# A change to a kernel

A Trainium2 kernel in raw Bass for eight cores. Each change is traced through the code before it is run; then its result is given, and at the end why.

## The inputs

From the reference program:

~~~python
D_MODEL = 1024
BATCH = 1
SEQ = 1024
DEPTH = 1
CHUNK = 64
PLE_DIM = 256
EPS = 1e-6
A_HEADS = 8
A_HEAD_DIM = 64
A_WIDTH = A_HEADS * A_HEAD_DIM
A_LOOKBACK = 8
A_BAND = A_LOOKBACK + 1
REL_CLIP = 128
N_REL = 2 * REL_CLIP + 1
B_HEADS = 4
B_KEY_DIM = 128
B_VAL_DIM = 128
B_QK_WIDTH = B_HEADS * B_KEY_DIM
B_V_WIDTH = B_HEADS * B_VAL_DIM
CONV_WIDTH = 4
B_CONV_CH = 2 * B_QK_WIDTH + B_V_WIDTH
D_FF = ((8 * D_MODEL // 3 + 255) // 256) * 256
N_BRANCH = 2
SPLIT_A = 3 * A_WIDTH
SPLIT_CONV = SPLIT_A + B_CONV_CH
SPLIT_Z = SPLIT_CONV + B_V_WIDTH
SPLIT_BETA = SPLIT_Z + B_HEADS
SPLIT_DECAY = SPLIT_BETA + B_HEADS
D_IN = SPLIT_DECAY + N_BRANCH * D_MODEL
kernel_name = "hybrid_chunked_attn_gated_deltanet_block"
_drawn_inputs = setup_inputs
def setup_inputs(seed: int = 0) -> dict:
    key = jax.random.key(seed)
    ks = jax.random.split(key, 24)
    f32 = jnp.float32
    def nrm(k, shape, scale):
        return jax.random.normal(k, shape, f32) * scale
    def gain(k, shape):
        return 1.0 + 0.1 * jax.random.normal(k, shape, f32)
    x = jax.random.normal(ks[0], (BATCH, SEQ, D_MODEL), f32)
    p = jax.random.normal(ks[1], (DEPTH, BATCH, SEQ, PLE_DIM), f32)
    g_mix = gain(ks[2], (DEPTH, D_MODEL))
    w_in = nrm(ks[3], (DEPTH, D_MODEL, D_IN), D_MODEL ** -0.5)
    conv_w = nrm(ks[4], (DEPTH, CONV_WIDTH, B_CONV_CH), CONV_WIDTH ** -0.5)
    a_log = jnp.log(jax.random.uniform(ks[5], (DEPTH, B_HEADS), f32, 1.0, 16.0))
    dt = jnp.exp(jax.random.uniform(ks[6], (DEPTH, B_HEADS), f32,
                                    np.log(1e-3), np.log(1e-1)))
    dt_bias = dt + jnp.log(-jnp.expm1(-dt))
    rel_bias = nrm(ks[7], (DEPTH, A_HEADS, N_REL), 0.1)
    w_onorm = gain(ks[8], (DEPTH, B_VAL_DIM))
    w_branch_a = nrm(ks[9], (DEPTH, A_WIDTH, D_MODEL), A_WIDTH ** -0.5)
    w_branch_b = nrm(ks[10], (DEPTH, B_V_WIDTH, D_MODEL), B_V_WIDTH ** -0.5)
    w_out = nrm(ks[11], (DEPTH, D_MODEL, D_MODEL), D_MODEL ** -0.5)
    g_ffn = gain(ks[12], (DEPTH, D_MODEL))
    w_gate_up = nrm(ks[13], (DEPTH, D_MODEL, 2 * D_FF), D_MODEL ** -0.5)
    w_down = nrm(ks[14], (DEPTH, D_FF, D_MODEL), D_FF ** -0.5)
    g_ple = gain(ks[15], (DEPTH, D_MODEL))
    w_ple_gate = nrm(ks[16], (DEPTH, D_MODEL, D_MODEL), D_MODEL ** -0.5)
    w_ple_proj = nrm(ks[17], (DEPTH, PLE_DIM, D_MODEL), PLE_DIM ** -0.5)
    g_final = gain(ks[18], (D_MODEL,))
    return {"x": x, "p": p, "g_mix": g_mix, "w_in": w_in, "conv_w": conv_w,
            "a_log": a_log, "dt_bias": dt_bias, "rel_bias": rel_bias, "w_onorm": w_onorm,
            "w_branch_a": w_branch_a, "w_branch_b": w_branch_b, "w_out": w_out,
            "g_ffn": g_ffn, "w_gate_up": w_gate_up, "w_down": w_down,
            "g_ple": g_ple, "w_ple_gate": w_ple_gate, "w_ple_proj": w_ple_proj,
            "g_final": g_final}
def setup_inputs(seed=0):
    import zlib
    import numpy as np
    out = dict(_drawn_inputs(seed))
    spreads = {}
    factors = {'rel_bias': 8.0, 'g_ple': 3.601}
    for name, (base, spread) in spreads.items():
        noise = np.random.default_rng([zlib.crc32(name.encode()), seed]).standard_normal(out[name].shape)
        drawn = base * np.exp(spread * noise) if base else spread * noise
        out[name] = __import__('jax').numpy.asarray(drawn.astype(out[name].dtype))
    for name, factor in factors.items():
        out[name] = (out[name] * factor).astype(out[name].dtype)
    return out
~~~

## The kernel

This version passes the check below. Parts that the changes do not touch are left out, as marked.

~~~python
import numpy as np
import concourse.bass as bass
from concourse import mybir
from contextlib import ExitStack
CORES, P, D = 8, 128, 1024
S = 1024
KT = D // P
HALF = KT // 2
TILES = S // P
OWN = S - P
A_HEADS, A_DIM, LOOKBACK, REL_CLIP, CHUNK = 8, 64, 8, 128, 64
PAIRS = A_HEADS // 2
# ... lines 13 to 18 stand in the diff
Q_COLS = P + 4
SUB = 32
ROUNDS = TILES // 2
# ... lines 22 to 27 left out
C_IDENT, C_ONES, C_CUM, C_MASK, C_ONORM, C_FOLD = 0, P, 2 * P, 3 * P, 4 * P, 5 * P
# ... lines 29 to 35 left out
THIRDS = ((0, OLD), (OLD, OLD + HALFW), (OLD + HALFW, S))
class Job:
    def __init__(self, kind, pieces, tokens=None, feature=None):
        self.kind, self.pieces, self.tokens, self.feature = kind, pieces, tokens, feature
        self.width = BANK if tokens is None else tokens[1] - tokens[0]
OWN_ORDER = (("conv_q", 0), ("key", 0), ("conv_q", 1), ("key", 1), ("query", 0), ("conv_q", 2), ("key", 2), ("query", 1),
             ("conv_q", 3), ("key", 3), ("query", 2), ("query", 3))
def early_jobs():
    jobs, n = [], 0
    def held(kind, feature, spans):
        nonlocal n
        for span in spans:
            jobs.append(Job(kind, [(n, k, k) for k in range(KT)], span, feature))
        n += 1
    for f in range(B_HEADS, FEATS):
# ... lines 51 to 58 stand in the diff
        else:
            held(kind, f, THIRDS[1:] if kind == "key" else ((OWN, S),))
# ... lines 61 to 64 left out
JOBS, N_EARLY = early_jobs()
Z_JOB = next(j for j, job in enumerate(JOBS) if job.kind == "z")
FIRST_MID = JOBS[Z_JOB].pieces[0][0]
def late_jobs(first):
    jobs, order, n = {}, [], first
# ... lines 70 to 75 left out
        for part in range(2):
# ... lines 77 to 93 left out
LATE, LATE_ORDER, N_BLOCKS = late_jobs(N_EARLY)
FIRST_LATE = LATE[("out", 0)].pieces[0][0]
# ... lines 96 to 102 stand in the diff
_last_use = {job_of(name).pieces[i][0]: (name, i) for name, i in _order}
for _name, _i in _order:
# ... lines 105 to 110 left out
        BLOCK_MARK[_b] = _count
    if _ends_job:
        JOB_MARK[_name] = _count
EARLY_RAW, WIDE_RAW, EARLY_W, MID_W, LATE_W = 2, 1 + TILES, 3, 4, 5
OLD_W = EARLY_W + MID_W + LATE_W
FIRST_OLD = 2 * B_HEADS
def raw_slot(n):
    return n % EARLY_RAW if n < N_WIDE else (n - N_WIDE + EARLY_RAW) % (EARLY_RAW + WIDE_RAW)
def w_slot(n):
# ... lines 120 to 126 stand in the diff
    turn = (n - FIRST_LATE) % (EARLY_W + LATE_W)
    if turn < LATE_W:
        return EARLY_W + MID_W + turn
    return (w_slot(FIRST_LATE - EARLY_W) + turn - LATE_W) % EARLY_W
# ... lines 131 to 133 left out
def weights_before(n):
    last = before(w_slot, n)[0]
# ... lines 136 to 140 left out
    if last is None and n >= FIRST_MID:
        return max(job.pieces[-1][0] for job in JOBS if job.kind in ("key", "value"))
# ... lines 143 to 148 stand in the diff
        n += 1
    return n
FIRST_JOBS = 3
ATTENTION_SLOTS = A_HEADS + 2
# ... lines 153 to 159 stand in the diff
    gates = [(j, i) for j in range(Z_JOB + 1, len(JOBS)) for i in range(KT)]
    steps += [gates[n:n + HALF] for n in range(0, 2 * KT, HALF)]
    gates = gates[2 * KT:]
# ... lines 163 to 166 left out
PIECES = steps_of_pieces()
ATTENTION0 = len(PIECES) - ATTENTION_SLOTS
ENDED = [[j for j, i in pieces if i == KT - 1] for pieces in PIECES]
_begun = [max((JOBS[j].pieces[i][0] for j, i in pieces), default=0) for pieces in PIECES]
BEGUN = [max(_begun[:n + 1]) for n in range(len(PIECES))]
CONV_JOBS = [j for j, job in enumerate(JOBS) if job.kind == "conv"]
# ... lines 173 to 190 stand in the diff
    def put(step, name, n=0):
        at.setdefault(step, []).append((name, n))
    put(1, "cols")
# ... lines 194 to 199 stand in the diff
    put(2, "silu", B_HEADS)
# ... lines 201 to 206 stand in the diff
        put(step + 3, "diag", h)
# ... lines 208 to 215 stand in the diff
        for k in range(begun, begun + count):
            put(step, "solve", k)
        begun += count
# ... lines 219 to 234 stand in the diff
        if t:
            put(c0 + 3 * t, "ks", t)
        put(c0 + 3 * t + 1, "tr", t)
        put(c0 + 3 * t + 2, "ds", t)
    last = c0 + 3 * (TILES - 1)
# ... lines 240 to 242 left out
    for n, step in enumerate((c0 + 10, c0 + 16, last + 2, last + 2)):
        put(step, "bias", n)
# ... lines 245 to 252 stand in the diff
WIDE_STEP = ATTENTION0 - 7
WEIGHTS_BY = []
for _step in range(len(PIECES)):
# ... lines 256 to 261 stand in the diff
    def freed(n):
        if n < N_WIDE:
# ... lines 264 to 266 left out
    first = N_WIDE + WIDE_RAW
    return sorted(range(EARLY_RAW, first), key=lambda n: (freed(n), n)) + list(range(first, N_BLOCKS))
RAW_ORDER = raw_order()
def hybrid_block(nc, x_t, x_own, p_t, blocks, consts_d, params_d, gains_d, bias_d, out_d, gc_rows):
    f32, f32r = mybir.dt.float32, mybir.dt.float32r
    ALU, ACT, AX = mybir.AluOpType, mybir.ActivationFunctionType, mybir.AxisListType
    ctx = ExitStack()
    with ctx:
        BASE, K = 16512, 1024
        PAD = CONV - 1
        def at(name, shape, dt, offset):
            return nc.alloc_sbuf_tensor_at(name, shape, dt, offset=BASE + int(offset) + (64 if offset >= 104 * K else 0))
        h_old = [at(f"h_old{n}", [P, KT, OLD], f32r, 12 * K * n) for n in range(2)]
        h_new = at("h_new", [P, 2, KT, WINDOW], f32r, 24 * K)
# ... lines 281 to 286 left out
        first_ones = at("first_ones", [P, P], f32, 152 * K)
        gc_t = at("gc_t", [MATS, P], f32, 153 * K)
# ... lines 289 to 295 stand in the diff
        qa = at("qa", [P, PAIRS, P], f32, 18 * K)
        qb = at("qb", [P, B_HEADS, P], f32, 20 * K)
        gcb = [at(f"gcb{n}", [P, TILES, P], f32, (114 + 4 * n) * K) for n in range(2)]
        dec7 = at("dec7", [P, B_HEADS, P], f32, 122 * K)
        squared = at("squared", [P, TILES, P], f32, 124 * K)
# ... lines 301 to 307 stand in the diff
        TTc = at("TTc", [P, MATS, SUB], f32, 203 * K)
        ROUND = 2 * B_HEADS
# ... lines 310 to 352 left out
        rstd_tok, neg_own = tiny("rstd_tok", 40), tiny("neg_own", 8)
# ... lines 354 to 370 left out
        def w_columns(n, a, part):
            w = w_part(n, a)
            return w[:, part, :] if EARLY_W <= w_slot(n) < EARLY_W + MID_W else w[:, part * BANK:(part + 1) * BANK]
# ... lines 374 to 376 left out
        ident = consts[:, C_IDENT:C_IDENT + P]
# ... lines 378 to 384 left out
        pair_a = ctx.enter_context(nc.psum_tensor("pair_a", [P, 2 * BANK], f32))
        one2 = ctx.enter_context(nc.psum_tensor("one2", [P, 2 * BANK], f32))
# ... lines 387 to 393 stand in the diff
            return bank.rearrange("p (m i) -> p m i", i=n)
        tok_ps, kk_ps = by_head(one2[:, :]), by_head(pair_b[:, :])
        turn_ps, state_ps = by_head(one[0]), by_head(one[1])
# ... lines 397 to 403 stand in the diff
            return [sem(n) for n in names.split()]
        params_loaded, consts_loaded, own_loaded, p_loaded, out_stored = sems(
            "params_loaded consts_loaded own_loaded p_loaded out_stored")
        x_loaded = [sem(f"x_loaded{k}") for k in range(KT)]
# ... lines 408 to 411 left out
        hi_made, lo_made, multiplied, emptied_dve, emptied_act = sems(
            "hi_made lo_made multiplied emptied_dve emptied_act")
        h_hi_made, h_lo_made, sq_act, sq_added, sum_ready, rstd_made, rows_made, cols_ready, cols_read = sems(
            "h_hi_made h_lo_made sq_act sq_added sum_ready rstd_made rows_made cols_ready cols_read")
        wg_zeroed, wg_hi, wg_made, g8_ready = sems("wg_zeroed wg_hi wg_made g8_ready")
# ... lines 417 to 432 stand in the diff
            "x_made x_sq xg_made hT_ready hT_hi hT_lo rstdx_made")
        sil_made, hid_made, hidT_ready, hidT_hi, hidT_lo, p_hi, p_lo, sig_made, out_act, out_dve, merge_read, gate_made, z_made = sems(
            "sil_made hid_made hidT_ready hidT_hi hidT_lo p_hi p_lo sig_made out_act out_dve merge_read gate_made z_made")
        def lo_wait(eng, n):
            eng.wait_ge(lo_made, n + 1)
# ... lines 438 to 444 stand in the diff
            nc.vector.tensor_tensor(w_part(n, 1), raw_block(n), w_part(n, 0).bitcast(f32), ALU.subtract).then_inc(lo_made, 1)
        class Ahead:
# ... lines 447 to 452 left out
        def bank_of(j):
            return banks[bank_number(j)]
        def job_done(eng, name):
            eng.wait_ge(multiplied, JOB_MARK[name])
        def emptied(eng, j):
            eng.wait_ge(emptied_act if EMPTIED_BY_ACT[j] else emptied_dve, EMPTIED[j])
# ... lines 459 to 462 left out
        def tile_of(t):
            return slice(t * P, (t + 1) * P)
        def window(tokens):
            return slice(tokens[0] - OLD, tokens[1] - OLD)
        def half_of(c):
            return slice(c * BANK, (c + 1) * BANK)
        def col(a, t, h):
            return a[:, t * B_HEADS + h:t * B_HEADS + h + 1]
        def cols(a, t):
            return a[:, t * B_HEADS:(t + 1) * B_HEADS].unsqueeze(2).to_broadcast([P, B_HEADS, P])
        def of_head(a, h):
            return a[:, :].rearrange("p (t h) -> p h t", h=B_HEADS)[:, h, :]
        def mats(r):
            return slice(ROUND * r, ROUND * (r + 1))
        def quarter(n):
            return slice(SUB * n, SUB * (n + 1))
        def tap(f, w):
            return params[:, P_CONV + CONV * f + w:P_CONV + CONV * f + w + 1]
        def moved(buf, s):
            return buf[:, PAD - s:PAD - s + S].rearrange("p (t i) -> p t i", i=P)
# ... lines 483 to 512 left out
        def _(pool):
# ... lines 514 to 517 left out
            for step in range(ATTENTION0):
                for name, n in STAGES[step]:
# ... lines 520 to 524 left out
                    if name == "kk":
                        pool.wait_ge(gcb_loaded[n % 2], 16 * (n // 2 + 1))
                        g.tensor_tensor(gcb[n % 2][:, :, :], gcb[n % 2][:, :, :],
                                        decay_mask.unsqueeze(1).to_broadcast([P, TILES, P]), ALU.add).then_inc(dtmp_made, 1)
                    if name == "diag":
                        pool.wait_ge(aT_made, n + 1)
# ... lines 531 to 537 stand in the diff
                            pool.wait_ge(tt_made, 1)
                            for T in T64:
# ... lines 540 to 552 left out
        def _(act):
# ... lines 554 to 585 left out
            A(rstd[:, :], rstd[:, :], ACT.Exp, scale=-0.5).then_inc(rstd_made, 1)
            def silu(f):
                act.wait_ge(conv_made, CONV_FEATURES.index(f) + 1)
                table("silu_and_others")
                dst = kvb[:, :, f, :] if f < FEATS else qb[:, f - FEATS, :]
                A(dst, dst, ACT.Silu).then_inc(silu_made, 1)
            def empty(j):
# ... lines 593 to 602 stand in the diff
                    A(z_unit[:, :], bank_of(j), ACT.Exp, scale=neg_own[:, 0:1]).then_inc(emptied_act, 1)
                else:
                    A(gate_sb[:, half_of(c - 1)], bank_of(j), ACT.Copy, scale=rstd_tok[:, 32:33]
                      ).then_inc(emptied_act, 1)
            def ended_before(step):
                if step:
# ... lines 609 to 618 stand in the diff
                    if name == "decay":
                        log_exp()
# ... lines 621 to 627 left out
                    if name == "cum":
                        log_exp()
                        act.wait_ge(gc_ready, 1)
                        A(gc_sb[:, :], one[1][:, 0:MATS], ACT.Copy).then_inc(gc_read, 1)
                        A(neg_gc[:, :], one[1][:, 0:MATS], ACT.Copy, scale=-1.0)
                        A(gam[:, :], one[1][:, 0:MATS], ACT.Exp).then_inc(gc_read, 1)
                        A(g_end[:, :], one[1][:, MATS:2 * MATS], ACT.Exp).then_inc(gc_read, 1)
                    if name == "gc":
                        act.wait_ge(gct_ready, 1)
                        A(gc_t[:, :], pair_b[0:MATS, 0:P], ACT.Copy).then_inc(gct_made, 1)
                        act.wait_ge(gct_made, 1)
                        act.dma_start(gc_rows, gc_t[:, :]).then_inc(gc_stored, 16)
                        log_exp()
                        act.wait_ge(gdiff_made, 1)
# ... lines 642 to 651 stand in the diff
                        A(of_head(rinv, n), of_head(ln_ss, n), ACT.Exp, scale=0.5).then_inc(r_made, 1)
                    if name == "prep":
                        log_exp()
                        act.wait_ge(dtmp_made, n + 1)
                        act.wait_ge(cb_made, n + 1)
                        own = TILES - 1
                        A(dec7[:, n, :], gcb[n % 2][:, own, :], ACT.Exp, bias=col(neg_gc, own, n))
# ... lines 659 to 664 stand in the diff
                        A(Ns32[quarter(3), :, :], n32_ps[1][quarter(3), :, :], ACT.Copy, scale=-1.0).then_inc(ns32_made, 1)
                    if name == "u32":
# ... lines 667 to 671 left out
                    if name == "n64":
                        act.wait_ge(n64_ready, n + 1)
                        A(Ns64[UPPER, :, :], n64_ps[UPPER, :, :], ACT.Copy, scale=-1.0).then_inc(ns64_made, 1)
# ... lines 675 to 688 stand in the diff
                            last = A(kvb[:, n, h, :], turn_ps[:, h, :], ACT.Copy, scale=col(rinv, n, h))
                        last.then_inc(vtok_made, 1)
# ... lines 691 to 708 left out
                    if name == "bias":
                        act.wait_ge(tr_ready, (3, 5, TILES, TILES)[n])
                        if n == A_HEADS // 2 - 1:
                            act.wait_ge(ds_ready, TILES - 1)
                        two = slice(2 * n, 2 * n + 2)
                        act.dma_start(bias[:, two, :], bias_d[:, two, :]).then_inc(bias_loaded[n], 16)
                    if name == "osum":
# ... lines 716 to 720 left out
                        A(ro[:, :], ln_o[:, :], ACT.Exp, scale=-0.5).then_inc(o_inv_made, 1)
                ahead.to(weights_by(step))
# ... lines 723 to 729 stand in the diff
                if u < A_HEADS:
                    act.wait_ge(max_made, u + 1)
                    if u >= 2:
                        act.wait_ge(prT_ready, u - 1)
                    A(pr[u % 2][:, :], sc[u % 2][:, :], ACT.Exp, bias=nmax[:, u % 2:u % 2 + 1],
                      accum_out=row_sum[:, u % 4:u % 4 + 1]).then_inc(pr_made, 1)
                if u == A_HEADS - 1:
                    act.wait_ge(yT_ready, 1)
                    A(yT[1][0][:, :, :], by_head(pair_a[:, half_of(1)]), ACT.Copy).then_inc(yT_hi, 1)
                if 1 <= u <= A_HEADS:
                    act.wait_ge(prT_ready, u)
                    if u >= 3:
                        act.wait_ge(oa_ready, u - 2)
# ... lines 743 to 833 left out
        def _(dve):
            V = nc.vector
            TTs, STT, TS = V.tensor_tensor, V.scalar_tensor_tensor, V.tensor_scalar
# ... lines 837 to 860 left out
                    add_squares(k - 3)
            ahead.to(EARLY_W - 1)
# ... lines 863 to 872 stand in the diff
                dve.drain()
                last = TS(dst, src[:, Q_COLS - P:], tap(f, CONV - 1), None, ALU.mult)
# ... lines 875 to 878 left out
            def empty(j):
                job, f = JOBS[j], JOBS[j].feature
                job_done(dve, j)
                src, norm = bank_of(j)[:, :job.width], rstd[:, job.tokens[0]:job.tokens[1]]
                if job.kind == "conv":
                    buf = convin[f % 2]
                    TTs(buf[:, PAD + job.tokens[0]:PAD + job.tokens[1]], src, norm, ALU.mult).then_inc(emptied_dve, 1)
                elif job.kind == "key":
                    TTs(ka[:, f, window(job.tokens)], src, norm, ALU.mult).then_inc(emptied_dve, 1)
                else:
                    more = bank_of(j)[:, job.width:2 * job.width]
                    if job.kind == "conv_q":
                        f -= FEATS
                        dst = cq[:, :]
                    else:
                        dst = qa[:, f, :]
                    V.tensor_copy(dst, more)
                    dve.drain()
                    TTs(dst, src, dst, ALU.add).then_inc(emptied_dve, 1)
                    dve.drain()
                    last = TTs(dst, dst, norm, ALU.mult)
                    if job.kind == "conv_q":
                        taps_of_query(qb[:, f, :], dst, FEATS + f).then_inc(conv_made, 1)
# ... lines 902 to 921 left out
            for step in range(ATTENTION0):
                if step < RECURSION0:
                    ahead.to(weights_by(step - 1))
                for name, n in STAGES[step]:
# ... lines 926 to 938 left out
                    if name == "taps":
                        taps(convin[n % 2], n).then_inc(conv_made, 1)
                    if name == "rates":
# ... lines 942 to 948 left out
                        STT(g4, g4, -1.0, per_head, ALU.mult, ALU.mult).then_inc(g_made, 1)
                    if name == "ends":
                        dve.wait_ge(gc_read, 3)
                        TTs(gdiff[:, :], one[1][:, MATS:2 * MATS], gc_sb[:, :], ALU.subtract).then_inc(gdiff_made, 1)
# ... lines 953 to 964 stand in the diff
                    if name == "prep":
                        dve.wait_ge(dec_made, n + 1)
                        dve.wait_ge(kk_ready, n + 1)
# ... lines 968 to 986 stand in the diff
                        V.transpose(Tc[:, :, :].rearrange("p m j -> p j m"), Y[:, :, :].rearrange("p i j -> p j i")
                                    ).then_inc(inv_made, 1)
                    if name == "ks":
                        dve.wait_ge(ks_ready, n)
                        dve.wait_ge(vtok_made, n + 1)
# ... lines 992 to 1135 left out
        def _(pe):
            mm, tr = nc.tensor.matmul, nc.tensor.transpose
            PASSES = ((0, 0), (0, 1), (1, 0))
            def marked(last, name, i):
                if (name, i) in MARKED:
                    last.then_inc(multiplied, 1)
            FIRST_LO = PASSES[1:]
            def piece(j, i, passes=PASSES):
                job = JOBS[j]
                n, part, k = job.pieces[i]
                first, end = i == 0, i == len(job.pieces) - 1
                if first or job.pieces[i - 1][0] != n:
# ... lines 1148 to 1156 stand in the diff
                    both = bank_of(j)[:, :2 * job.width].rearrange("p (a n) -> p a n", a=2)
                    if not first:
# ... lines 1159 to 1168 left out
            def gates(k, a):
                first, end = k + a == 0, k == KT - 1 and a == 1
# ... lines 1171 to 1198 left out
            def key(t):
                return lambda h: kvb[:, t, B_HEADS + h, :]
            last_query = max(j for j, job in enumerate(JOBS) if job.kind == "query")
# ... lines 1202 to 1208 stand in the diff
                rows = slice(A_DIM * (h % 2), A_DIM * (h % 2 + 1))
                for a, e in ((0, BANK), (BANK, WINDOW)):
                    last = mm(pair_a[:, a:e], qa[rows, h // 2, :], ka[rows, h // 2, a:e], start=True, stop=True)
                last.then_inc(sc_ready, 1)
            for step in range(ATTENTION0):
                for place, (name, n) in enumerate(STAGES[step]):
# ... lines 1215 to 1229 left out
                    if name == "tok":
# ... lines 1231 to 1239 left out
                        last.then_inc(tok_ready, 1)
                    if name == "kk":
                        if n:
                            pe.wait_ge(aT_made, n)
# ... lines 1244 to 1248 left out
                        last.then_inc(kk_ready, 1)
                    if name == "n32":
                        pe.wait_ge(inv_made, 1)
# ... lines 1252 to 1258 stand in the diff
                                last = mm(n32_ps[half][b, m, :], aT_all[a, ROUND * n + m, b], Tc[a, ROUND * n + m, :],
                                          start=True, stop=True)
# ... lines 1261 to 1272 left out
                    if name == "n64":
# ... lines 1274 to 1277 left out
                        else:
                            pe.wait_ge(aT_made, B_HEADS)
# ... lines 1280 to 1283 left out
                    if name == "u64":
                        pe.wait_ge(ns64_made, n + 1)
                        if n:
                            pe.wait_ge(tt_final, n)
                        for m in range(ROUND):
# ... lines 1289 to 1313 stand in the diff
                    if name == "tr":
                        pe.wait_ge(tt_final, n // 2 + 1)
                        if n:
                            pe.wait_ge(R_made, n)
# ... lines 1318 to 1323 stand in the diff
                        if n < TILES - 1:
                            heads(state_ps, lambda h: kdec_all[:, h, n, :], lambda h: w_[:, h, :], ds_ready)
# ... lines 1326 to 1328 left out
                    if name == "kq":
                        pe.wait_ge(silu_made, len(CONV_FEATURES))
# ... lines 1331 to 1343 left out
            def stream(name, x, out, start=0, end=None, begins=True, ends=True):
                pieces = LATE[name].pieces
                for i in range(len(pieces))[start:end]:
                    n, part, k = pieces[i]
# ... lines 1348 to 1460 left out
def held(w):
    k, n = w.shape[0] // P, w.shape[1] // P
    return w.reshape(k, P, n, P).transpose(2, 1, 0, 3).reshape(n, P, k * P)
def streamed(w):
    k, n = w.shape[0] // (2 * P), w.shape[1] // BANK
    return w.reshape(k, 2, P, n, BANK).transpose(3, 0, 2, 1, 4).reshape(n, k, P, 2 * BANK)
def kernel(**inputs):
    import concourse.bacc as bacc
    from concourse.bass_utils import run_bass_kernel_spmd
    a = {k: np.asarray(v) for k, v in inputs.items()}
# ... lines 1471 to 1477 stand in the diff
    o += 4 * qkv
    w_gates8 = w_in[:, o:o + 8].reshape(KT, P, 8).transpose(1, 0, 2).reshape(P, 8 * KT)
    gates = streamed(w_in[:, o + 8:o + 8 + 2 * D])
# ... lines 1481 to 1487 stand in the diff
        parts += [down[name[2], name[1]] if name[0] == "down" else late[name[0]][name[1], start // 2:end // 2]]
    blocks = np.concatenate([x.reshape(-1, P, 2 * BANK) for x in parts]).astype(f, copy=False)
# ... lines 1490 to 1494 left out
    taps = a["conv_w"][0].reshape(CONV, 3, B_HEADS, P)[:, [2, 1, 0]].reshape(CONV, 12, P)
# ... lines 1496 to 1509 left out
    for c in range(CORES):
        own = slice(c * P, (c + 1) * P)
        tokens = np.zeros((S, D), f)
# ... lines 1513 to 1520 left out
    aps = [nc.dram_tensor(n, v.shape, mybir.dt.float32, kind="ExternalInput").ap() for n, v in maps[0].items()]
    aps.append(nc.dram_tensor("out", (P, D), mybir.dt.float32, kind="ExternalOutput").ap())
    aps.append(nc.dram_tensor("gc_rows", (TILES * B_HEADS, P), mybir.dt.float32, kind="Internal").ap())
# ... lines 1524 to 1526 left out
~~~

## The check

Each version is built for the chip and then run in the instruction-level simulator with its race detector on. The run must end, and the outputs must be finite and agree with the reference within bounds. A version can fail by a data race, a semaphore race, a deadlock, NaN or inf, wrong values, a read of memory that it has not written, or a refusal by the build. The simulator fills memory that was never written with NaN and refuses most reads of bytes that still belong to an earlier tile.

## Change 1, to the kernel above

~~~diff
--- before.py
+++ after.py
@@ -13,6 +13,7 @@
 WINDOW = 5 * P
 OLD = S - WINDOW
 HALFW = WINDOW // 2
+VALUE_TILES = WINDOW // P
 BANK = 512
 B_HEADS, B_DIM, CONV = 4, 128, 4
 FEATS = 2 * B_HEADS
@@ -51,8 +52,9 @@
         held("conv", f, THIRDS)
     for f in range(B_HEADS):
         held("conv", f, THIRDS)
-    for f in range(PAIRS):
-        held("value", f, THIRDS[1:])
+    for t in range(VALUE_TILES):
+        jobs.append(Job("value", [(n + k // 2, k % 2, k) for k in range(KT)], None, t))
+    n += KT // 2
     for kind, f in OWN_ORDER:
         if kind == "conv_q":
             held(kind, FEATS + f, ((S - Q_COLS, S),))
@@ -96,7 +98,10 @@
 N_WIDE = FIRST_MID
 JOB_MARK, BLOCK_MARK, MARKED = {}, {}, set()
 _count = 0
-_order = [(j, i) for j in range(len(JOBS)) for i in range(KT)]
+VALUE_JOBS = [j for j, job in enumerate(JOBS) if job.kind == "value"]
+_order = [(j, i) for j in range(VALUE_JOBS[0]) for i in range(KT)]
+_order += [(j, i) for i in range(KT) for j in VALUE_JOBS]
+_order += [(j, i) for j in range(VALUE_JOBS[-1] + 1, len(JOBS)) for i in range(KT)]
 _order += [(name, i) for name, start, end in LATE_ORDER for i in range(start, end)]
 def job_of(name):
     return LATE[name] if isinstance(name, tuple) else JOBS[name]
@@ -120,7 +125,7 @@
     if n < FIRST_OLD:
         return n % EARLY_W
     if n < FIRST_MID:
-        return (2, 0, 1, OLD_W)[(n - FIRST_OLD) % (EARLY_W + 1)]
+        return (2, 0, OLD_W, 1)[(n - FIRST_OLD) % (EARLY_W + 1)]
     if n < FIRST_LATE:
         turn = (n - FIRST_MID) % (MID_W + EARLY_W)
         return EARLY_W + turn if turn < MID_W else (turn - MID_W + 2) % EARLY_W
@@ -143,6 +148,10 @@
     return last
 RAW_BEFORE = [before(raw_slot, n) for n in range(N_BLOCKS)]
 W_BEFORE = [weights_before(n) for n in range(N_BLOCKS)]
+LAST_OLD = max(j for j, job in enumerate(JOBS) if job.tokens is not None and job.tokens[0] < OLD)
+FIRST_IN_OLD = next(n for n in range(N_BLOCKS) if w_slot(n) == OLD_W)
+def mark_before(n):
+    return JOB_MARK[LAST_OLD] if n == FIRST_IN_OLD else BLOCK_MARK[W_BEFORE[n]]
 def makeable(b):
     n = 0
     while n + 1 < N_BLOCKS and (W_BEFORE[n + 1] is None or W_BEFORE[n + 1] <= b):
@@ -153,7 +162,11 @@
 def steps_of_pieces():
     steps = []
     for j in range(FIRST_JOBS, Z_JOB + 1):
-        if JOBS[j].kind in ("value", "key", "z"):
+        if JOBS[j].kind == "value":
+            if j == VALUE_JOBS[0]:
+                for i in range(KT):
+                    steps += [[(v, i) for v in VALUE_JOBS[:2]], [(v, i) for v in VALUE_JOBS[2:]]]
+        elif JOBS[j].kind in ("key", "z"):
             steps += [[(j, i) for i in range(HALF)], [(j, i) for i in range(HALF, KT)]]
         else:
             steps.append([(j, i) for i in range(KT)])
@@ -173,18 +186,21 @@
 LAST_THIRD = {JOBS[j].feature: n for n, j in enumerate(CONV_JOBS) if JOBS[j].tokens[1] == S}
 CONV_FEATURES = [JOBS[j].feature for j, job in enumerate(JOBS)
                  if job.kind == "conv_q" or job.kind == "conv" and job.tokens[1] == S]
-FOUR_BANKS = max(j for j, job in enumerate(JOBS) if job.kind == "value") - 1
 def bank_number(j):
-    return j % 4 if j < FOUR_BANKS else (j - FOUR_BANKS) % 2
+    if j <= VALUE_JOBS[-1]:
+        return (0, 4, 5, 6, 1)[JOBS[j].feature] if j in VALUE_JOBS else j % 4
+    return (j - VALUE_JOBS[-1] - 1) % 2
 ON_BANK_BEFORE = [max((m for m in range(j) if bank_number(m) == bank_number(j)), default=None) for j in range(len(JOBS))]
 EMPTIED_BY_ACT = [job.kind in ("value", "z", "gate") for job in JOBS]
 EMPTIED = [sum(1 for m in range(j + 1) if EMPTIED_BY_ACT[m] == EMPTIED_BY_ACT[j]) for j in range(len(JOBS))]
 def end_of(j):
     return next((n for n, js in enumerate(ENDED) if j in js), -1)
-HEAD_STEPS = (4, 8, 12, 15)
-INVERSE0 = 17
-SOLVES_AT = {19: 1, 20: 2, 22: 2, 23: 2, 24: 2, 25: 2, 26: 2, 27: 2, 28: 2, 29: 2, 30: 2, 31: 2, 32: 2, 33: 3, 34: 2}
-LEVELS0 = max(SOLVES_AT) + 3
+HEAD_STEPS = (4, 6, 9, 12)
+INVERSE0 = 15
+SOLVES_AT = {15: 1, 16: 4, 17: 4, 18: 4, 19: 4, 20: 4, 21: 2, 22: 2, 23: 2, 24: 2, 25: 1}
+TAPS_AT = {2: 31, 3: 37}
+SILUS_AT = (24, 24, 38, 40)
+LEVELS0 = 37
 RECURSION0 = LEVELS0 + 3
 def stages():
     at = {}
@@ -194,6 +210,7 @@
     put(1, "decay")
     put(1, "rates")
     put(1, "tap", B_HEADS)
+    put(1, "tap_end", B_HEADS)
     put(1, "taps", B_HEADS)
     put(2, "cum")
     put(2, "ends")
@@ -201,6 +218,8 @@
     put(3, "gc")
     for h, step in enumerate(HEAD_STEPS):
         put(step, "tok", h)
+        put(step, "ss", h)
+        put(step + 1, "norm", h)
         put(step + 1, "kdec", h)
         put(step + 1, "kk", h)
         put(step + 2, "prep", h)
@@ -208,8 +227,11 @@
     for f in range(1, B_HEADS):
         put(end_of(CONV_JOBS[3 * f + 2]) + 2, "silu", B_HEADS + f)
     for j in CONV_JOBS[5::3]:
-        put(end_of(j), "tap", JOBS[j].feature)
-        put(end_of(j) + 1, "taps", JOBS[j].feature)
+        f = JOBS[j].feature
+        step = TAPS_AT.get(f, end_of(j) + 1)
+        put(step - 1, "tap", f)
+        at.setdefault(step, []).insert(0, ("tap_end", f))
+        put(step, "taps", f)
     put(INVERSE0, "inv")
     begun = 1
     for step, count in SOLVES_AT.items():
@@ -219,16 +241,12 @@
     assert begun == SUB - 1
     put(max(SOLVES_AT) + 1, "back")
     for f in range(B_HEADS):
-        put(17 if f < 2 else 23, "silu", f)
+        put(SILUS_AT[f], "silu", f)
     r0 = LEVELS0
     for r in range(ROUNDS):
         put(r0 - 1 + 2 * r, "spread", r)
         for n, name in enumerate(("n32", "u32", "n64", "u64")):
             put(r0 + 2 * r + n, name, r)
-    values = [j for j, job in enumerate(JOBS) if job.kind == "value" and job.tokens[1] == S]
-    for f, j in enumerate(values):
-        put(end_of(j) + 4, "va", 2 * f)
-        put(end_of(j) + 5, "va", 2 * f + 1)
     c0 = RECURSION0
     for t in range(TILES):
         put(c0 + 3 * t - (1 if t else 0), "vtok", t)
@@ -245,8 +263,13 @@
     put(last + 3, "osum")
     put(ATTENTION0 - 1, "onorm")
     put(ATTENTION0 - 1, "score")
-    return [at.get(n, []) for n in range(ATTENTION0)]
+    return [sorted(at.get(n, []), key=lambda stage: stage[0] == "taps") for n in range(ATTENTION0)]
 STAGES = stages()
+SILU_ORDER = []
+for _step in range(ATTENTION0):
+    SILU_ORDER += [n for name, n in STAGES[_step] if name == "silu"]
+    SILU_ORDER += [JOBS[j].feature for j in (ENDED[_step - 1] if _step else ()) if JOBS[j].kind == "conv_q"]
+SILUS_OF_V = max(SILU_ORDER.index(f) for f in range(B_HEADS)) + 1
 def count_before(name, step, place):
     return sum(1 for n in range(step + 1) for at, (what, _) in enumerate(STAGES[n])
                if what == name and (n < step or at < place))
@@ -256,6 +279,8 @@
     _more = 3 if _step >= WIDE_STEP else 1
     WEIGHTS_BY.append(min(makeable(BEGUN[_step] - 1),
                           max(BEGUN[_step] + EARLY_W, WEIGHTS_BY[-1] + _more if _step else 0)))
+for _step in range(end_of(LAST_OLD) + 1, len(PIECES)):
+    WEIGHTS_BY[_step] = max(WEIGHTS_BY[_step], FIRST_IN_OLD)
 def weights_by(step):
     return WEIGHTS_BY[step] if step >= 0 else EARLY_W - 1
 def raw_order():
@@ -289,7 +314,6 @@
         rstd = at("rstd", [P, S], f32, 160 * K)
         kvb = at("kvb", [P, TILES, FEATS, P], f32, 64 * K)
         convin = [at(f"convin{n}", [P, PAD + S], f32, 96 * K + 4128 * n) for n in range(2)]
-        va_f = [buf[:, PAD:PAD + WINDOW] for buf in convin]
         cq = at("cq", [P, Q_COLS], f32, 121 * K)
         va_tok = at("va_tok", [P, 5, PAIRS * P], f32, 104 * K)
         ka = at("ka", [P, PAIRS, WINDOW], f32, 8 * K)
@@ -301,7 +325,6 @@
         aT_all = at("aT_all", [P, MATS, P], f32, 128 * K)
         kdec_all = at("kdec_all", [P, B_HEADS, TILES, P], f32, 144 * K)
         Lc = at("Lc", [P, MATS, SUB], f32, 203 * K)
-        X = at("X", [P, SUB, SUB], f32, 114 * K)
         Y = at("Y", [P, SUB, SUB], f32, 118 * K)
         solved = at("solved", [P, 256], f32, 124 * K)
         Tc = at("Tc", [P, MATS, SUB], f32, 114 * K)
@@ -387,7 +410,7 @@
         pair_b = ctx.enter_context(nc.psum_tensor("pair_b", [P, 2 * BANK], f32))
         acc = [acc2[:, n * BANK:(n + 1) * BANK] for n in range(2)]
         one = [one2[:, n * BANK:(n + 1) * BANK] for n in range(2)]
-        banks = [*acc, pair_a[:, 0:BANK], pair_a[:, BANK:2 * BANK]]
+        banks = [*acc, pair_a[:, 0:BANK], pair_a[:, BANK:2 * BANK], *one, pair_b[:, BANK:2 * BANK]]
         def by_head(bank):
             return bank.rearrange("p (h i) -> p h i", i=P)
         def blocks_of(bank, n):
@@ -397,7 +420,7 @@
         kq_ps, q_ps = by_head(pair_b[:, 0:BANK]), by_head(pair_b[:, BANK:2 * BANK])
         n32_ps = [blocks_of(pair_a[:, n * BANK:n * BANK + BANK // 2], SUB) for n in range(2)]
         u32_ps = [blocks_of(pair_a[:, n * BANK + BANK // 2:(n + 1) * BANK], SUB) for n in range(2)]
-        n64_ps, u64_ps = (blocks_of(pair_b[:, n * BANK:(n + 1) * BANK], 64) for n in range(2))
+        n64_ps = u64_ps = blocks_of(pair_b[:, 0:BANK], 64)
         def sem(name):
             return ctx.enter_context(nc.semaphore(name))
         def sems(names):
@@ -417,16 +440,16 @@
         rate_made, decay_in, decay_ln, g_made, gc_ready, gc_read, gct_ready, gct_made, gc_done, gdiff_made = sems(
             "rate_made decay_in decay_ln g_made gc_ready gc_read gct_ready gct_made gc_done gdiff_made")
         tap_made, conv_made, silu_made = sems("tap_made conv_made silu_made")
-        tok_ready, kk_ready, r_made, cb_made, dtmp_made, dec_made, kdec_made, aT_made, diag_made = sems(
-            "tok_ready kk_ready r_made cb_made dtmp_made dec_made kdec_made aT_made diag_made")
+        tok_ready, kk_ready, squares_made, ss_made, r_made, cb_made, dtmp_made, dec_made, kdec_made, aT_made, diag_made, ck_made = sems(
+            "tok_ready kk_ready squares_made ss_made r_made cb_made dtmp_made dec_made kdec_made aT_made diag_made ck_made")
         tt_made, inv_made, spread_made, t64_made, n32_ready, ns32_made, u32_ready, t32_made, n64_ready, ns64_made, u64_ready, tt_final = sems(
             "tt_made inv_made spread_made t64_made n32_ready ns32_made u32_ready t32_made n64_ready ns64_made u64_ready tt_final")
         v_ready, vtok_made, ks_ready, R_made, tr_ready, w_made, ds_ready, kept_made, state_made = sems(
             "v_ready vtok_made ks_ready R_made tr_ready w_made ds_ready kept_made state_made")
         kq_ready, q_made, pT_made, qs_ready, oq_made, gamq_made, o_made, o_inv_made, o_normed, yb_made = sems(
             "kq_ready q_made pT_made qs_ready oq_made gamq_made o_made o_inv_made o_normed yb_made")
-        va_ready, va_made, sc_ready, sc_read, max_made, pr_made, prT_ready, prT_made, oa_ready, ya_made = sems(
-            "va_ready va_made sc_ready sc_read max_made pr_made prT_ready prT_made oa_ready ya_made")
+        sc_ready, sc_read, max_made, pr_made, prT_ready, prT_made, oa_ready, ya_made = sems(
+            "sc_ready sc_read max_made pr_made prT_ready prT_made oa_ready ya_made")
         yT_ready, yT_hi, yT_lo, merged_made, mT_ready, mT_hi, mT_lo = sems(
             "yT_ready yT_hi yT_lo merged_made mT_ready mT_hi mT_lo")
         x_made, x_sq, xg_made, hT_ready, hT_hi, hT_lo, rstdx_made = sems(
@@ -438,7 +461,7 @@
         def make_hi(act, n):
             act.wait_ge(raw_loaded[raw_slot(n)], 16 * (RAW_BEFORE[n][1] + 1))
             if W_BEFORE[n] is not None:
-                act.wait_ge(multiplied, BLOCK_MARK[W_BEFORE[n]])
+                act.wait_ge(multiplied, mark_before(n))
             nc.scalar.activation(w_part(n, 0), raw_block(n), ACT.Copy).then_inc(hi_made, 1)
         def make_lo(dve, n):
             dve.wait_ge(hi_made, n + 1)
@@ -531,7 +554,8 @@
                         if n + 2 < B_HEADS:
                             load_gc(n + 2)
                         for q in range(4):
-                            g.tensor_copy(Lc[quarter(q), n::B_HEADS, :], aT_all[quarter(q), n::B_HEADS, quarter(q)])
+                            g.tensor_scalar(Lc[quarter(q), n::B_HEADS, :], aT_all[quarter(q), n::B_HEADS, quarter(q)],
+                                            -1.0, None, ALU.mult)
                         pool.drain().then_inc(diag_made, 1)
                     if name == "spread":
                         if n == 0:
@@ -593,10 +617,7 @@
                 job_done(act, j)
                 c = JOBS[j].feature
                 if JOBS[j].kind == "value":
-                    act.wait_ge(conv_made, CONV_FEATURES.index(2 + c % 2) + 1)
-                    if c >= 2:
-                        act.wait_ge(va_ready, 2 * c - 2)
-                    A(va_f[c % 2][:, window(JOBS[j].tokens)], bank_of(j)[:, :JOBS[j].width], ACT.Copy).then_inc(emptied_act, 1)
+                    A(va_tok[:, c, :], bank_of(j), ACT.Copy, scale=rstd_tok[:, 8 * c:8 * c + 1]).then_inc(emptied_act, 1)
                 elif c == 0:
                     log_exp()
                     A(z_sb[:, :], bank_of(j), ACT.Copy, scale=rstd_tok[:, 32:33])
@@ -609,10 +630,17 @@
                     return ENDED[step - 1]
                 return range(FIRST_JOBS)
             for step in range(ATTENTION0):
+                for j in ended_before(step):
+                    if j in VALUE_JOBS:
+                        empty(j)
                 for name, n in STAGES[step]:
                     if name == "tap":
                         emptied(act, CONV_JOBS[LAST_THIRD[n] - 1])
                         A(kvb[:, 0:5, n, :], moved(convin[n % 2], 0)[:, 0:5, :], ACT.Copy, scale=tap(n, CONV - 1)
+                          ).then_inc(tap_made, 1)
+                    if name == "tap_end":
+                        emptied(act, CONV_JOBS[LAST_THIRD[n]])
+                        A(kvb[:, 5:, n, :], moved(convin[n % 2], 0)[:, 5:, :], ACT.Copy, scale=tap(n, CONV - 1)
                           ).then_inc(tap_made, 1)
                     if name == "silu":
                         silu(n)
@@ -642,10 +670,10 @@
                         A(kds[:, :], gdiff[:, :], ACT.Exp).then_inc(gc_done, 1)
                     if name == "tok":
                         act.wait_ge(tok_ready, n + 1)
+                        A(squared[:, :, :], tok_ps, ACT.Square).then_inc(squares_made, 1)
+                    if name == "norm":
                         log_exp()
-                        for t in range(TILES):
-                            A(squared[:, t, :], tok_ps[:, t, :], ACT.Square, accum_out=col(ss, t, n))
-                        act.drain()
+                        act.wait_ge(ss_made, n + 1)
                         A(of_head(ln_ss, n), of_head(ss, n), ACT.Ln, bias=eps_col)
                         act.drain()
                         A(of_head(rk, n), of_head(ln_ss, n), ACT.Exp, scale=-0.5)
@@ -659,6 +687,11 @@
                         for t in range(TILES):
                             last = A(gcb[n % 2][:, t, :], gcb[n % 2][:, t, :], ACT.Exp, bias=col(c_b, t, n))
                         last.then_inc(dec_made, 1)
+                    if name == "diag" and n == B_HEADS - 1:
+                        act.wait_ge(ck_made, 1)
+                        for t in range(TILES):
+                            last = A(kdec_all[:, n, t, :], tok_ps[:, t, :], ACT.Copy, scale=col(c_k, t, n))
+                        last.then_inc(kdec_made, 1)
                     if name == "n32":
                         act.wait_ge(n32_ready, n + 1)
                         A(Ns32[quarter(1), :, :], n32_ps[0][quarter(1), :, :], ACT.Copy, scale=-1.0)
@@ -675,14 +708,6 @@
                     if name == "u64":
                         act.wait_ge(u64_ready, n + 1)
                         A(aT_all[LOWER, mats(n), UPPER], u64_ps[LOWER, :, :], ACT.Copy).then_inc(tt_final, 1)
-                    if name == "va":
-                        act.wait_ge(va_ready, n + 1)
-                        f = n // 2
-                        act.wait_ge(cols_read, 1)
-                        for tile in range(4) if n % 2 == 0 else range(4, 5):
-                            last = A(va_tok[:, tile, f * P:(f + 1) * P], turn_ps[:, tile % 4, :], ACT.Copy,
-                                     scale=rstd_tok[:, 8 * tile:8 * tile + 1])
-                        last.then_inc(va_made, 1)
                     if name == "vtok":
                         act.wait_ge(v_ready, n + 1)
                         for h in range(B_HEADS):
@@ -723,7 +748,7 @@
                 for j in ended_before(step):
                     if JOBS[j].kind == "conv_q":
                         silu(JOBS[j].feature)
-                    elif EMPTIED_BY_ACT[j]:
+                    elif EMPTIED_BY_ACT[j] and j not in VALUE_JOBS:
                         empty(j)
             log_exp()
             for u in range(ATTENTION_SLOTS):
@@ -863,10 +888,10 @@
             def taps(buf, f):
                 dst = kvb[:, :, f, :]
                 dve.drain()
-                dve.wait_ge(tap_made, LAST_THIRD[f] // 3 + 1)
-                TS(dst[:, 5:, :], moved(buf, 0)[:, 5:, :], tap(f, CONV - 1), None, ALU.mult)
+                dve.wait_ge(tap_made, 2 * (LAST_THIRD[f] // 3) + 2)
                 for s in range(1, CONV):
-                    dve.drain()
+                    if s > 1:
+                        dve.drain()
                     last = STT(dst, moved(buf, s), tap(f, CONV - 1 - s), dst, ALU.mult, ALU.add)
                 return last
             def taps_of_query(dst, src, f):
@@ -953,12 +978,18 @@
                         TS(ngam[:, :], gam[:, :], -1.0, None, ALU.mult)
                         dve.drain()
                         STT(lb[:, :], gc_sb[:, :], -1.0, lb[:, :], ALU.mult, ALU.subtract)
+                    if name == "ss":
+                        dve.wait_ge(squares_made, n + 1)
+                        V.tensor_reduce(of_head(ss, n), squared[:, :, :], AX.X, ALU.add).then_inc(ss_made, 1)
                     if name == "kdec":
                         dve.wait_ge(gc_done, 1)
                         dve.wait_ge(r_made, n + 1)
                         TTs(of_head(c_b, n), of_head(lb, n), of_head(ln_ss, n), ALU.subtract).then_inc(cb_made, 1)
                         TTs(of_head(c_w, n), of_head(beta, n), of_head(rk, n), ALU.mult)
-                        TTs(of_head(c_k, n), of_head(kds, n), of_head(rk, n), ALU.mult)
+                        last = TTs(of_head(c_k, n), of_head(kds, n), of_head(rk, n), ALU.mult)
+                        if n == B_HEADS - 1:
+                            last.then_inc(ck_made, 1)
+                            continue
                         dve.drain()
                         TTs(kdec_all[:, n, :, :], tok_ps, of_head(c_k, n).unsqueeze(2).to_broadcast([P, TILES, P]), ALU.mult
                             ).then_inc(kdec_made, 1)
@@ -968,19 +999,17 @@
                         TTs(aT_all[:, n::B_HEADS, :], kk_ps, gcb[n % 2][:, :, :], ALU.mult).then_inc(aT_made, 1)
                     if name == "inv":
                         dve.wait_ge(diag_made, B_HEADS)
-                        V.transpose(X[:, :, :], Lc[:, :, :].rearrange("p m i -> p i m"))
-                        dve.drain()
-                        TS(Y[:, :, :], X[:, :, :], -1.0, None, ALU.mult)
+                        V.transpose(Y[:, :, :], Lc[:, :, :].rearrange("p m i -> p i m"))
                         dve.drain()
                         V.memset(Y[:, :, :].rearrange("p i j -> p (i j)")[:, ::SUB + 1], 1.0)
                     if name == "solve":
                         rest = SUB - 1 - n
                         step_of = solved[:, 0:rest * n].rearrange("p (i j) -> p i j", j=n)
                         dve.drain()
-                        TTs(step_of, X[:, n + 1:, n:n + 1].to_broadcast([P, rest, n]),
+                        TTs(step_of, Y[:, n + 1:, n:n + 1].to_broadcast([P, rest, n]),
                             Y[:, n:n + 1, 0:n].to_broadcast([P, rest, n]), ALU.mult)
                         dve.drain()
-                        TTs(Y[:, n + 1:, 0:n], Y[:, n + 1:, 0:n], step_of, ALU.subtract)
+                        TTs(Y[:, n + 1:, 0:n], Y[:, n + 1:, 0:n], step_of, ALU.add)
                     if name == "back":
                         dve.drain()
                         V.transpose(TTc[:, :, :].rearrange("p m i -> p i m"), Y[:, :, :]).then_inc(tt_made, 1)
@@ -1148,9 +1177,13 @@
                     lo_wait(pe, n)
                 if first and ON_BANK_BEFORE[j] is not None:
                     emptied(pe, ON_BANK_BEFORE[j])
+                if first and j == VALUE_JOBS[1]:
+                    pe.wait_ge(kdec_made, B_HEADS)
+                    pe.wait_ge(aT_made, B_HEADS)
                 if job.tokens is None:
+                    own = tile_of(job.feature if job.kind == "value" else VALUE_TILES - 1)
                     for a, b in PASSES:
-                        last = mm(bank_of(j), h_new[:, a, k, OWN - OLD:WINDOW], w_columns(n, b, part),
+                        last = mm(bank_of(j), h_new[:, a, k, own], w_columns(n, b, part),
                                   start=(first and a + b == 0), stop=(end and a == 1))
                 elif job.kind in ("conv_q", "query"):
                     w = [w_part(n, a)[:, part * P:(part + 1) * P] for a in range(2)]
@@ -1202,7 +1235,6 @@
             def scores(h):
                 if h == 0:
                     emptied(pe, last_query)
-                    pe.wait_ge(va_made, 2 * PAIRS)
                     pe.wait_ge(tt_final, ROUNDS)
                 else:
                     pe.wait_ge(sc_read, h)
@@ -1252,7 +1284,7 @@
                         if n:
                             pe.wait_ge(t32_made, n)
                         else:
-                            emptied(pe, FOUR_BANKS - 1)
+                            emptied(pe, VALUE_JOBS[0] - 1)
                         for m in range(ROUND):
                             for half in range(2):
                                 a, b = quarter(2 * half), quarter(2 * half + 1)
@@ -1289,25 +1321,15 @@
                             last = mm(u64_ps[LOWER, m, :], Ns64[UPPER, m, :], aT_all[UPPER, ROUND * n + m, UPPER],
                                       start=True, stop=True)
                         last.then_inc(u64_ready, 1)
-                    if name in ("va", "vtok"):
-                        turned_values, turned_v = count_before("va", step, place), count_before("vtok", step, place)
-                        if turned_values:
-                            pe.wait_ge(va_made, turned_values)
-                        if turned_v:
-                            pe.wait_ge(vtok_made, turned_v)
-                        if name == "va":
-                            f = n // 2
-                            if n == 0:
-                                pe.wait_ge(kdec_made, B_HEADS)
-                            emptied(pe, max(j for j, job in enumerate(JOBS) if job.kind == "value" and job.feature == f))
-                            for tile in range(4) if n % 2 == 0 else range(4, 5):
-                                last = tr(turn_ps[:, tile % 4, :], va_f[f % 2][:, tile_of(tile)], ident)
-                            last.then_inc(va_ready, 1)
+                    if name == "vtok":
+                        pe.wait_ge(silu_made, SILUS_OF_V)
+                        if n:
+                            pe.wait_ge(vtok_made, n)
                         else:
-                            pe.wait_ge(silu_made, FEATS)
-                            for h in range(B_HEADS):
-                                last = tr(turn_ps[:, h, :], kvb[:, n, h, :], ident)
-                            last.then_inc(v_ready, 1)
+                            emptied(pe, VALUE_JOBS[-1])
+                        for h in range(B_HEADS):
+                            last = tr(turn_ps[:, h, :], kvb[:, n, h, :], ident)
+                        last.then_inc(v_ready, 1)
                     if name == "ks":
                         pe.wait_ge(state_made, n)
                         heads(state_ps, key(n), lambda h: state[:, h, :], ks_ready)
@@ -1318,6 +1340,7 @@
                             heads(state_ps, lambda h: aT_all[:, n * B_HEADS + h, :], lambda h: R[:, h, :], tr_ready)
                         else:
                             pe.wait_ge(vtok_made, 1)
+                            emptied(pe, VALUE_JOBS[-1])
                             heads(state_ps, lambda h: aT_all[:, h, :], lambda h: kvb[:, 0, h, :], tr_ready)
                     if name == "ds":
                         pe.wait_ge(w_made, n + 1)
@@ -1471,7 +1494,8 @@
     f = np.float32
     w_in = a["w_in"][0]
     aw, qkv = A_HEADS * A_DIM, B_HEADS * B_DIM
-    qa, ka, va = (held(w_in[:, aw * n:aw * (n + 1)]) for n in range(3))
+    qa, ka = (held(w_in[:, aw * n:aw * (n + 1)]) for n in range(2))
+    va = streamed(w_in[:, 2 * aw:3 * aw])
     o = 3 * aw
     qb, kb, vb = (held(w_in[:, o + qkv * n:o + qkv * (n + 1)]) for n in range(3))
     z = streamed(w_in[:, o + 3 * qkv:o + 4 * qkv])
@@ -1481,7 +1505,7 @@
     wa, wb = streamed(a["w_branch_a"][0]), streamed(a["w_branch_b"][0])
     gu = a["w_gate_up"][0].reshape(D, 2, GROUPS, GROUP).transpose(0, 2, 1, 3).reshape(D, 2 * D_FF)
     up, down = streamed(gu), streamed(a["w_down"][0])
-    parts = [kb, vb, va, *({"conv_q": qb, "key": ka, "query": qa}[kind][n:n + 1] for kind, n in OWN_ORDER), z, gates]
+    parts = [kb, vb, va[0], *({"conv_q": qb, "key": ka, "query": qa}[kind][n:n + 1] for kind, n in OWN_ORDER), z, gates]
     late = {"branch_a": wa, "branch_b": wb, "out": streamed(a["w_out"][0]), "up": up,
             "proj": streamed(a["w_ple_proj"][0]), "ple": streamed(a["w_ple_gate"][0])}
     for name, start, end in LATE_ORDER:
~~~

### Trace

**Step 1. Hunks in order.**
- `VALUE_TILES` = 640/128 = 5.
- `early_jobs`: eight transposed value jobs become five token-tile jobs over four blocks.
- `_order` interleaves the values by piece.
- `w_slot` cycle becomes (2, 0, OLD_W, 1); `mark_before` is new.
- `steps_of_pieces`: 16 value steps.
- `bank_number` now reaches 4, 5, 6 for values.
- `HEAD_STEPS`, `INVERSE0`, `SOLVES_AT`, `TAPS_AT`, `SILUS_AT` are set; `tap_end`, `ss`, `norm` are added; `va` is removed; `taps` sorts last.
- `SILU_ORDER` and `SILUS_OF_V` are new; `WEIGHTS_BY` gets a floor.
- `va_f` and `X` are removed; `banks` has seven entries; `n64_ps` and `u64_ps` share a bank.
- Semaphores: `squares_made`, `ss_made`, `ck_made` in; `va_*` out.
- Pool diag negates. ACT: value empties first, `tap_end`, Square, head 3's kdec. DVE: taps, `ss`, kdec, solve. PE: waits, `vtok`.
- Host: `va` is streamed.

**Step 2. Jobs and steps.** Conv jobs are 0..23 and values 24..28. Then conv_q0 is 29, key0 30 and 31, conv_q1 32. Steps start at job 3, so conv fills 0..20 and values 21..36, two steps per k; jobs 24 and 25 end at 35, jobs 26..28 at 36. Conv_q0 is step 37. The old eight values also took 16 steps, and old `LEVELS0` = 34+3 = 37, so the later schedule does not move.

**Step 3. Weight layout.** `streamed` gives (1, 4, P, 1024), so `va[0]` is four blocks, each with rows 2b and 2b+1 side by side. Pieces `(n + k // 2, k % 2, k)` pick block b and half k%2. The slots 2, 0, 12, 1 are outside 3..6, so `w_columns` takes the flat slice. The tile is `tile_of(feature)`, 0:128 to 512:640, inside `h_new`'s 640; z keeps tile 4 = 512:640. Start falls on i=0, a=b=0 only. Correct products.

**Step 4. Marks.** Does PE issue the order that `_order` counts? Steps hold (24,i),(25,i), then (26..28,i), i ascending: identical. Block 8 ends at (28,1), block 11 at (28,7).

**Step 5. Weight slots.** Blocks 8, 9, 11 go to slots 2, 0, 1, which held blocks 5, 6, 7. Block 10 is the first in OLD_W. It waits `JOB_MARK[LAST_OLD]`; the last job with tokens[0] < 384 is 21, the last reader of `h_old`. That wait stands only under `W_BEFORE[n] is not None`; lines 136 to 140, which set that value, are left out. At step 19 the floor is 10. ACT making hi 10 needs raw slot 0 back, hence DVE's lo 8, made when DVE enters step 20 at latest. DVE's printed stage at step 19 is solve, which waits on nothing from ACT. No cycle.

**Step 6. PSUM banks.** Job 24 takes bank 0 after job 20, job 28 bank 1 after 21; `ON_BANK_BEFORE` waits for both. Jobs 25..27 take one[0], one[1] and the second half of pair_b. These held `tok_ps` and `kk_ps`. PE waits `kdec_made` 4 and `aT_made` 4 at job 25's first piece, ahead of 26 and 27. Those counts are the last readers of tok and kk. Jobs 29 and 30 reuse banks 0 and 1 after 24 and 28. `n32` waits for job 23 emptied, and DVE empties in order, so pair_a is free. `vtok` 0 and `tr` 0 wait for job 28 emptied before rewriting one[0] and one[1].

**Step 7. One bank for n64 and u64.** n64 uses UPPER rows and u64 LOWER, disjoint quadrants if each is 64 rows. `u64` waits `ns64_made`, so ACT's read is over. Even if the next round's n64 met ACT's u64 copy, the PSUM page of the Trainium skill says different quadrants of one bank may be accessed together. `start=True` clears only the quadrants written. In ACT's stage order u64(r) also precedes u32(r+1), at the same step.

**Step 8. Solve in place.** Y = -L off the diagonal. Step k changes columns 0..k-1 of rows above k, so at step n column n of the rows beyond still holds -L. Old: Y -= L·Y; new: Y += (-L)·Y. Equal. Counts: 1+20+8+1 = 30, begun 31 = SUB-1, so the assert holds. At n=15 and n=16, `solved` takes 240 of 256. Drains surround each pair.

**Step 9. Y's bytes.** Y is 118K..122K, over `gcb[1]` and over `cq` at 121K. `inv` waits `diag_made` 4, which follows `aT_made` 4, the last gcb read. `back` runs at 26; `cq` is first written after job 29, step 37. Tc at 114K lands over the dead `gcb[0]`.

**Step 10. Norms and head 3's kdec.** ACT Square writes `squared` and increments; DVE reduces after `squares_made`; ACT `norm` waits `ss_made`, one step later. The next Square is after that norm. DVE kdec waits `r_made`. For n=3 DVE increments `ck_made` and leaves; ACT at step 15 waits for it, then writes kdec and makes the fourth `kdec_made`. Can that increment meet a wait meant for one of DVE's three? It follows `ck_made`, which DVE issues behind kdec 2 and later drains, so the counts stay in order.

**Step 11. Taps.** `tap_made` is now two per feature; index 6 waits 14 and index 7 waits 16. ACT issues tap and tap_end in feature order (30/31 for 2, 36/37 for 3). `tap_end` waits for the last third's emptying, which DVE already had to do before its own taps. No conv job writes convin after feature 3, and `va_f` is gone, so the delay to 31 and 37 is harmless. `conv_made` order stays 4..7, 0..3, then 8, since conv_q0 is emptied after step 37.

**Step 12. Silu count.** Order is 4, 5, 6, 7, 0, 1 (24), then 2 and 8 (38), then 3 (40). Index 8 gives `SILUS_OF_V` = 9. PE's `vtok` 0 is at step 40, and ACT's silu 3 stands before its own `vtok` there. No deadlock.

**Step 13. Removed waits.** `va_made` in `scores` goes; PE has already waited in `vtok` for job 28 emptied, which is ACT's last `va_tok` write. The `cols_read` wait guarded `rstd_tok`, whose writer is in left-out lines. ACT's value empties follow PE's marks, which follow `aT_made` 4 and `kdec_made` 4, long after stage `cols` at step 1 with drains between on both DVE and ACT. Ordered either way.

**Step 14. Weighing.** Nothing printed fails. The riskiest new access is block 10 written over `h_old`; `return JOB_MARK[LAST_OLD] if n == FIRST_IN_OLD` closes it, given a non-None `W_BEFORE[10]`. Next is the values' use of one2 and pair_b, closed by `pe.wait_ge(kdec_made, B_HEADS)` and `pe.wait_ge(aT_made, B_HEADS)`. The forecast is a pass; the residual risk is a race through unseen lines.

Verdict before the run: it passes the check (chance of passing: 77 in 100).

### Result

The version passed the check. It also gave the right result on a Trainium2 chip.

## Why change 1 passed

A near version failed with a data race:

~~~text
RaceCondition: Single-core race (core 0)
READ(kvb_66) without proper synchronization with prior op WRITE(kvb_66) which is Activation instruction #152, but this READ is only synchronized with Activation instructions through #151.
Prior Instruction I-840 : ACT Activation wait:S[conv_made]>=8 out=[dt.float32@kvb_66_set+384:[[8192, 128], [1024, 8], [1, 128]]] in=[dt.float32@kvb_66_set+384:[[8192, 128], [1024, 8], [1, 128]], 0, 1, 0] func=ActivationFunctionType.Silu  update:S[silu_made]++1
[cut]
~~~

From that version to this one:

~~~diff
--- before.py
+++ after.py
@@ -266,4 +266,9 @@
     return [sorted(at.get(n, []), key=lambda stage: stage[0] == "taps") for n in range(ATTENTION0)]
 STAGES = stages()
+SILU_ORDER = []
+for _step in range(ATTENTION0):
+    SILU_ORDER += [n for name, n in STAGES[_step] if name == "silu"]
+    SILU_ORDER += [JOBS[j].feature for j in (ENDED[_step - 1] if _step else ()) if JOBS[j].kind == "conv_q"]
+SILUS_OF_V = max(SILU_ORDER.index(f) for f in range(B_HEADS)) + 1
 def count_before(name, step, place):
     return sum(1 for n in range(step + 1) for at, (what, _) in enumerate(STAGES[n])
@@ -1318,5 +1323,5 @@
                         last.then_inc(u64_ready, 1)
                     if name == "vtok":
-                        pe.wait_ge(silu_made, FEATS)
+                        pe.wait_ge(silu_made, SILUS_OF_V)
                         if n:
                             pe.wait_ge(vtok_made, n)
~~~

The easiest place to break is the count PE waits for before `vtok` 0 transposes `kvb[:, n, h, :]`. `SILUS_AT = (24, 24, 38, 40)` moves the last value feature's Silu behind a query's. ACT issues silus for features 4, 5, 6, 7, 0, 1, then 2 and conv_q 0 (feature 8) at step 38, then feature 3 at step 40. Feature 3 is therefore the ninth increment of `silu_made`.

The near version waited `silu_made` >= `FEATS`, which is 8, and conv_q 0's Silu can supply the eighth. The message fits: the unordered WRITE has `func=ActivationFunctionType.Silu`, waits `conv_made` >= 8 (`CONV_FEATURES.index(3) + 1`) and starts at `kvb_66_set+384`, or 3 × 128, feature 3. The read is synchronised only through ACT #151, one short. The printed part of the message does not name the instruction that makes the READ; likely it is PE's `tr(turn_ps[:, h, :], ...)` with h = 3.

`SILUS_OF_V`, taken from the issue order, is 9. The rule comes from the code and the message: where a wait on a counting semaphore is all that orders a read after its writers, and each writer increments it, the wait must reach the increment of the last writer. In the kernel before the change, silus 0 to 3 stood at steps 17 and 23, ahead of conv_q 0's at 38, so 8 was enough. The near version on a chip: not run.

The trace in hindsight. Step 12 decided it: it lists the silu order through 2 and 8 at step 38 and 3 at step 40, and gets `SILUS_OF_V` = 9. It closed only "No deadlock", without saying that 8 would leave feature 3's write unordered, and step 14 ranked other accesses as riskiest.

Steps 5 and 14 rest on left-out lines for block 10 lying "over `h_old`", for a non-None `W_BEFORE[10]` and for when lo 8 is made. Step 7 takes UPPER and LOWER as 64 rows, and step 13 cannot see the writer of `rstd_tok`, which is in left-out lines. The pass with the race detector on, and the right result on the chip, settle these doubts for the runs made.

To carry over. When a schedule change moves producers that share one counting semaphore, recount, in the producer's issue order, which increment belongs to the last needed write; a total such as `FEATS` holds only while no other producer's increment comes in between.
